# A change to a kernel

A Trainium2 kernel in raw Bass. Each change is traced through the code before it is run; then its result is given, and at the end why.

## The inputs

From the reference program:

~~~python
D_MODEL = 1024
BATCH = 1
SEQ = 1024
DEPTH = 1
N_MIXERS = 4
EPS = 1e-6
SB_HEADS = 16
SB_HEAD_DIM = D_MODEL // SB_HEADS
SB_WIDTH = SB_HEADS * SB_HEAD_DIM
SB_BLOCK = 128
HG_HEAD_DIM = 128
HG_WIDTH = D_MODEL
HG_HEADS = HG_WIDTH // HG_HEAD_DIM
HG_CHUNK = 64
M2_WIDTH = 2 * D_MODEL
M2_HEAD_DIM = 64
M2_HEADS = M2_WIDTH // M2_HEAD_DIM
M2_GROUPS = 8
M2_STATE = 128
M2_CONV = 4
M2_CHUNK = 128
M2_CONV_DIM = M2_WIDTH + 2 * M2_GROUPS * M2_STATE
M2_IN = M2_WIDTH + M2_CONV_DIM + M2_HEADS
RET_HEADS = 4
RET_QK_DIM = D_MODEL // RET_HEADS
RET_V_WIDTH = 2 * D_MODEL
RET_V_DIM = RET_V_WIDTH // RET_HEADS
RET_CHUNK = 128
RET_ROT_BASE = 10000.0
RET_IN = 2 * D_MODEL + 2 * RET_V_WIDTH
kernel_name = "hybrid_interleaved_sb_hgrn2_ssd_retention"
F32 = jnp.float32
_drawn_inputs = setup_inputs
def setup_inputs(seed: int = 0) -> dict:
    key = jax.random.key(seed)
    ks = jax.random.split(key, 24)
    nA, nB, nC, nD = (_layers_of(m) for m in range(N_MIXERS))
    def w(k, shape, fan_in):
        return jax.random.normal(k, shape, F32) * (fan_in ** -0.5)
    def gain(k, shape):
        return 1.0 + 0.02 * jax.random.normal(k, shape, F32)
    dt0 = jnp.exp(jax.random.uniform(ks[12], (nC, M2_HEADS), F32, math.log(1e-3), math.log(1e-1)))
    return {
        "x": jax.random.normal(ks[0], (BATCH, SEQ, D_MODEL), F32),
        "norm_g": gain(ks[1], (DEPTH, D_MODEL)),
        "sb_w_in": w(ks[2], (nA, D_MODEL, 4 * SB_WIDTH), D_MODEL),
        "sb_w_out": w(ks[3], (nA, SB_WIDTH, D_MODEL), SB_WIDTH),
        "hg_w_in": w(ks[4], (nB, D_MODEL, 4 * HG_WIDTH), D_MODEL),
        "hg_lb_logits": 0.5 * jax.random.normal(ks[5], (DEPTH, HG_WIDTH), F32),
        "hg_norm_g": gain(ks[6], (nB, HG_WIDTH)),
        "hg_w_out": w(ks[7], (nB, HG_WIDTH, D_MODEL), HG_WIDTH),
        "m2_w_in": w(ks[8], (nC, D_MODEL, M2_IN), D_MODEL),
        "m2_conv_w": w(ks[9], (nC, M2_CONV, M2_CONV_DIM), M2_CONV),
        "m2_conv_b": 0.02 * jax.random.normal(ks[10], (nC, M2_CONV_DIM), F32),
        "m2_dt_bias": dt0 + jnp.log(-jnp.expm1(-dt0)),
        "m2_a_log": jnp.log(jax.random.uniform(ks[13], (nC, M2_HEADS), F32, 1.0, 16.0)),
        "m2_d": gain(ks[14], (nC, M2_HEADS)),
        "m2_norm_g": gain(ks[15], (nC, M2_WIDTH)),
        "m2_w_out": w(ks[16], (nC, M2_WIDTH, D_MODEL), M2_WIDTH),
        "ret_w_in": w(ks[17], (nD, D_MODEL, RET_IN), D_MODEL),
        "ret_w_out": w(ks[18], (nD, RET_V_WIDTH, D_MODEL), RET_V_WIDTH),
        "final_g": gain(ks[19], (D_MODEL,)),
    }
def setup_inputs(seed=0):
    import zlib
    import numpy as np
    out = dict(_drawn_inputs(seed))
    spreads = {}
    factors = {'norm_g': 4.656, 'final_g': 2.838}
    for name, (base, spread) in spreads.items():
        noise = np.random.default_rng([zlib.crc32(name.encode()), seed]).standard_normal(out[name].shape)
        drawn = base * np.exp(spread * noise) if base else spread * noise
        out[name] = __import__('jax').numpy.asarray(drawn.astype(out[name].dtype))
    for name, factor in factors.items():
        out[name] = (out[name] * factor).astype(out[name].dtype)
    return out
~~~

## The kernel

This version passes the check below. Parts that the changes do not touch are left out, as marked.

~~~python
from contextlib import ExitStack
import concourse.bass as bass
from concourse import mybir
ALU = mybir.AluOpType
ACT = mybir.ActivationFunctionType
F32 = mybir.dt.float32
F32R = mybir.dt.float32r
BF16 = mybir.dt.bfloat16
P = 128
D = 1024
S = 1024
HEADS = 16
HD = D // HEADS
PAIRS = HEADS // 2
KB = D // P
HALF = 512
GQ = HALF // P
SLOTS = 16
EPS = 1e-6
MASKED = -1e30
SCALE = HD ** -0.5
UNITS0 = 3
T_PER_PAIR, AV_PER_PAIR = 26, 24
def plan(with_v):
    out, t, av = [], 0, 0
    for s in range(SLOTS):
# ... lines 27 to 29 left out
        hh, grp = ((1, 1), (0, 0), (0, 1), (1, 0))[s // 4]
        blocks = (2 * (s % 4), 2 * (s % 4) + 1) if grp else (s % 4,)
# ... lines 32 to 39 left out
def t_base(p):
    if isinstance(p, int) and p == PAIRS:
        return t_base(PAIRS - 1) + T_PER_PAIR - 2
    return T_PER_PAIR * p + (2 - FIRST_SKIPS)
def av_base(p):
    return AV_PER_PAIR * p - FIRST_SKIPS
def is_last(p):
    return isinstance(p, int) and p == PAIRS - 1
def is_tail(p):
    return isinstance(p, int) and p == PAIRS
def is_first(p):
    return isinstance(p, int) and p == 0
def wait(eng, sem, value):
    if not isinstance(value, int) or value > 0:
        eng.wait_ge(sem, value)
# ... lines 55 to 62 left out
def v_t_at(p, s):
    return None if isinstance(p, int) and p >= PAIRS - 1 else STEADY[s][0]
def proj_slots(p):
    return range(4) if is_last(p) else range(SLOTS)
def kind_of(p, s):
    return "g" if is_last(p) else "kvqg"[s // 4]
def evac_at(p, s):
    if s % 2 or is_tail(p) or (is_first(p) and s == 0):
        return None
    number = 2 * UNITS0 + 8 * p + s // 2 - 1
    if s == 0:
        return "g", 1, number
    return (kind_of(p, s - 1), ((s - 1) % 4) // 2, number) if (s - 1) in proj_slots(p) else None
def gate_at(p, s):
    evac = evac_at(p, s)
    if is_last(p) and s == 6:
        return 1, 2 * p + 1
    if not evac or evac[0] != "g" or (is_last(p) and s == 4):
# ... lines 81 to 90 stand in the diff
    with ExitStack() as ctx:
        def sb(name, shape, dt=F32):
            return ctx.enter_context(nc.sbuf_tensor(name, shape, dt))
        def ps(name, shape, dt=F32):
            return ctx.enter_context(nc.psum_tensor(name, shape, dt))
        def sem(name):
            return ctx.enter_context(nc.semaphore(name))
        hT = sb("hT", [P, 2, KB, S], F32R)
        arena = sb("arena", [P, 2, 4, 2 * S], F32R)
        w_split = sb("w_split", [P, 2, 2, KB, P], F32R)
        w_raw = sb("w_raw", [P, 2, HALF])
        a_g = [sb("a_group0", [P, GQ, HALF]), sb("a_group1", [P, GQ, S])]
        rest = sb("rest", [P, 2, S + 1])
        aT = sb("aT", [P, 2, 2, HALF], F32R)
        aT_pad = sb("aT_pad", [P, 2, 2 * P], F32R)
        stage = sb("stage", [P, 2, HALF])
# ... lines 107 to 110 left out
        ident_bf = sb("ident_bf", [P, P], BF16)
        mask_bf = sb("mask_bf", [P, P], BF16)
        g_col = sb("g_col", [P, KB])
        ssq = sb("ssq", [P, 2 * KB])
        rstd = sb("rstd", [P, KB])
# ... lines 116 to 118 left out
        x_blocks = ([a_g[1][:, b, :] for b in range(4)]
                    + [a_g[0][:, 2 * b:2 * b + 2, :].rearrange("p a n -> p (a n)") for b in range(2)]
                    + [rest[:, b, 0:S] for b in range(2)])
        def q_of(par, hh):
            return arena[:, par, 0, hh * S:(hh + 1) * S]
        def k_of(par, hh, swapped):
            return arena[:, par, 2 if swapped else 1, hh * S:(hh + 1) * S]
        def v_of(par):
            return arena[:, par, 3, :].rearrange("p (b x d) -> p b x d", b=KB, x=4)
        def w_out_of(half, hl):
            return arena[:, half, 2 * hl:2 * hl + 2, :].rearrange("p a (b n) -> p (a b) n", n=HALF)
        z_ps = [ps(f"z_ps{b}", [P, S]) for b in range(2)]
        t_ps = [ps(f"t_ps{b}", [P, HALF]) for b in range(2)]
        proj_ps = ps("proj_ps", [P, HALF])
        o_ps = ps("o_ps", [P, HALF])
        y_banks = [proj_ps] + [z[:, c:c + HALF] for z in z_ps for c in (0, HALF)]
        four_banks = y_banks[1:]
        x_loaded = [sem(f"x_loaded{b}") for b in range(KB)]
        g_loaded = sem("g_loaded")
        consts_ready = sem("consts_ready")
        x_squared = sem("x_squared")
        mean_ready = sem("mean_ready")
# ... lines 141 to 146 stand in the diff
        w_loaded = [sem(f"w_loaded{b}") for b in range(2)]
        w_hi = sem("w_hi")
        w_ready = sem("w_ready")
        proj_done = sem("proj_done")
        stage_ready = sem("stage_ready")
        qk_hi = sem("qk_hi")
        qk_split = sem("qk_split")
        gate_sig = sem("gate_sig")
        gate_ready = sem("gate_ready")
        k_swapped = sem("k_swapped")
        z_ready = sem("z_ready")
        rest_ready = sem("rest_ready")
        beta_ready = sem("beta_ready")
# ... lines 160 to 168 left out
        o_hi = sem("o_hi")
        o_lo = sem("o_lo")
        o_stored = sem("o_stored")
        o_loaded = [sem(f"o_loaded{b}") for b in range(PAIRS - 1)]
# ... lines 173 to 182 stand in the diff
        out_ready = sem("out_ready")
        stored = [sem(f"stored{b}") for b in range(2)]
# ... lines 185 to 190 stand in the diff
        def out_of(b):
            return [stage[:, 0, :], stage[:, 1, :]] if b % 2 else [oT[:, 0:HALF], oT[:, HALF:S]]
        def split_of(p, half):
            if is_tail(p):
                cols = slice(half * HALF, (half + 1) * HALF)
                return hT[:, 0, PAIRS - 1, cols], hT[:, 1, PAIRS - 1, cols]
            return o_split[:, 0, :], o_split[:, 1, :]
        def load_x_block(eng, b):
            eng.dma_start(x_blocks[b], x[b * P:(b + 1) * P, :]).then_inc(x_loaded[b], 16)
        def over_pairs(eng, slot, last_slot=6):
            for s in range(SLOTS):
                slot(0, 0, s)
            with eng.Fori(0, (PAIRS - 2) // 2) as two:
                for odd in range(2):
                    for s in range(SLOTS):
# ... lines 206 to 211 left out
        def _(sp):
            wo_v = w_out.rearrange("(b p) n -> b p n", p=P)
            def load_w(n, half, buf, columns):
                wait(sp, w_ready, n - 1)
                sp.dma_start(w_raw[:, buf, :], w_in[bass.ds(columns, 1), half, :, :]
                             .rearrange("a p n -> (a p) n")).then_inc(w_loaded[buf], 16)
            def swap_k(p, par):
                sp.wait_ge(qk_split, 4 * p + 2)
                wait(sp, z_ready, SLOTS * p - SLOTS)
                for hh in range(2):
                    for to in range(2):
                        sp.dma_start(k_of(par, hh, True)[HD * to:HD * to + HD, :].bitcast(F32),
                                     k_of(par, hh, False)[HD * (1 - to):HD * (1 - to) + HD, :].bitcast(F32)
                                     ).then_inc(k_swapped, 16)
# ... lines 226 to 236 left out
            def slot(p, par, s):
                if s % 4 < 2 and not (isinstance(p, int) and p >= PAIRS - 1):
                    m = s // 4
                    columns = p + (2 * KB + 1, 1, 3 * KB, KB + 2)[m]
                    load_w(2 * (UNITS0 + 1 + m) + 8 * p + s % 4, s % 4, s % 4, columns)
                if s in (3, 7) and not is_first(p) and not is_tail(p):
                    half = s // 4
                    sp.wait_ge(o_lo, 2 * p - 1 + half)
                    for dram, hl in ((o_hi_dram, 0), (o_lo_dram, 1)):
                        sp.dma_start(dram[bass.ds(p - 1, 1), :, half * HALF:(half + 1) * HALF]
                                     .rearrange("a p n -> (a p) n"),
                                     o_split[:, hl, :].bitcast(F32)).then_inc(o_stored, 16)
                if s == 5 and not (isinstance(p, int) and p >= PAIRS - 1):
                    swap_k(p + 1, 1 - par)
# ... lines 251 to 256 left out
            for p in (PAIRS - 3, PAIRS - 2):
                for s in range(SLOTS):
                    if p == PAIRS - 2 and s in (12, 13):
                        n = 2 * UNITS0 + 8 * (PAIRS - 1) + s % 4
                        load_w(n, s % 4, s % 4, 3 * KB + PAIRS - 1)
                    else:
                        slot(p, p % 2, s)
            slot(PAIRS - 1, 1, 3)
            def load_wo(n):
                wait(sp, w_ready, 2 * UNITS0 + 8 * (PAIRS - 1) + 2)
                wait(sp, wo_ready, n - 1)
                sp.dma_start(w_raw[:, n % 2, :], wo_v[n % KB, :, (n // KB) * HALF:(n // KB + 1) * HALF]
                             ).then_inc(wo_loaded[n % 2], 16)
            def load_o(b):
                for dram, hl in ((o_hi_dram, 0), (o_lo_dram, 1)):
                    sp.dma_start(hT[:, hl, b, :].bitcast(F32), dram[b]).then_inc(o_loaded[b], 16)
            load_wo(0)
# ... lines 274 to 295 stand in the diff
            sp.dma_start(rest[:, 1, 0:S], final_g.rearrange("(a n) -> a n", a=1).to_broadcast([P, S])
                         ).then_inc(fg_loaded, 16)
            for n in range(4):
                load_x(n)
            load_wo(KB)
            load_wo(KB + 1)
            for n in range(4, 2 * KB):
                if n + 6 < 2 * KB:
                    load_wo(n + 6)
                load_x(n)
        @block.tensor
        def _(pe):
            def project(ring, bank, half, b):
                for n, (wl, hl) in enumerate(((0, 0), (0, 1), (1, 0))):
                    mm = nc.tensor.matmul(bank[:, :], w_split[:, ring, wl, b, :],
                                          hT[:, hl, b, half * HALF:(half + 1) * HALF],
                                          start=(b == 0 and n == 0), stop=(b == KB - 1 and n == 2))
                return mm
            def transpose_v(t_index, t_bank, half_index, buf):
                pe.wait_ge(stage_ready, half_index + 1)
                wait(pe, t_lo, t_index - 1)
                for b in range(GQ):
                    last = nc.tensor.transpose(t_ps[t_bank][:, b * P:(b + 1) * P],
                                               stage[:, buf, b * P:(b + 1) * P], ident[:, :])
                last.then_inc(t_done, 1)
            def transpose_x(n):
# ... lines 322 to 328 stand in the diff
            pe.wait_ge(consts_ready, 3)
            for n in range(4):
                transpose_x(n)
            for h, (kind, half) in enumerate(PROLOGUE):
                unit = "kvq".index(kind)
                wait(pe, stage_ready, h - 1)
                for b in range(KB):
                    pe.wait_ge(xt_lo, KB * half + b + 1)
                    pe.wait_ge(w_ready, 2 * unit + b // 4 + 1)
                    mm = project(unit % 2, (proj_ps, o_ps)[h % 2], half, b)
                    if h < 2 and KB * h + b + 4 < 2 * KB:
                        transpose_x(KB * h + b + 4)
                mm.then_inc(proj_done, 1)
                if h in (2, 4):
                    transpose_v(h // 2 - 1, h // 2 - 1, h - 1, 1)
# ... lines 344 to 400 stand in the diff
                for t, av, ahh, grp, j in av_at(p, s):
                    apar = 1 - par if s < 5 else par
                    pe.wait_ge(t_lo, t_base(p) + t + 1)
                    if j == 0:
                        group = {1: -1, 5: 0, 9: 1, 13: 2}[s]
                        wait(pe, o_summed, 4 * p + group)
                    rel = max(0, j - GQ * grp)
                    for hl in range(2):
# ... lines 409 to 413 left out
                        mm = nc.tensor.matmul(o_ps[:, c:HALF], v_of(apar)[:, j, 2 * ahh:2 * ahh + 2, :]
# ... lines 415 to 417 left out
                    mm.then_inc(av_done, 1)
                for t, av, thh, grp, j in units_at(p, s):
                    wait(pe, t_lo, t_base(p) + t - 1)
                    if j == 0:
                        pe.wait_ge(a_ready, SLOTS * p + (0 if s < 4 else 4 * (s // 4)))
                    for i2 in range(max(0, j - GQ * grp), GQ):
                        last = nc.tensor.transpose(t_ps[t % 2][:, i2 * P:(i2 + 1) * P],
                                                   a_g[grp][:, i2, j * P:(j + 1) * P], ident[:, :])
                    last.then_inc(t_done, 1)
# ... lines 427 to 434 stand in the diff
        def _(act):
            for b in range(0, KB, 2):
                load_x_block(act, b)
            act.wait_ge(consts_ready, 3)
            def root(cols, ready, count):
                act.wait_ge(ready, count)
                nc.scalar.activation(rstd[:, cols], ssq[:, cols], ACT.Sqrt, scale=1.0 / D,
                                     bias=eps_col[:, :]).then_inc(root_ready, 1)
            nc.scalar.activation(newton[:, 0:1], eps_col[:, :], ACT.Sqrt).then_inc(table_loaded, 1)
            def square_x(n, b):
                act.wait_ge(x_loaded[b], 16)
                wait(act, x_squared, n)
                nc.scalar.activation(oT[:, :], x_blocks[b], ACT.Square,
                                     accum_out=ssq[:, b:b + 1]).then_inc(x_squared, 1)
            def hi_x(n):
                half, b = n // KB, n % KB
                act.wait_ge(xt_done, n + 1)
                nc.scalar.activation(hT[:, 0, b, half * HALF:(half + 1) * HALF], four_banks[n % 4][:, :],
                                     ACT.Copy, scale=g_col[:, b:b + 1]).then_inc(xt_hi, 1)
# ... lines 454 to 456 left out
            root(slice(0, 4), x_squared, 2)
            for n, b in enumerate((4, 5, 6, 7)):
                square_x(2 + n, b)
            root(slice(4, 8), x_squared, 6)
            act.wait_ge(g_loaded, 16)
            def v_hi(par, half, t_index, t_bank):
                act.wait_ge(t_done, t_index + 1)
                nc.scalar.activation(v_of(par)[:, GQ * half:GQ * half + GQ, 0:4:3, :],
                                     t_ps[t_bank][:, :].rearrange("p (b x d) -> p b x d", b=GQ, x=2),
                                     ACT.Copy).then_inc(t_hi, 1)
            def to_stage(bank, h, buf):
# ... lines 468 to 473 stand in the diff
                    act.wait_ge(qk_split, h // 2)
                if h in (3, 5):
                    act.wait_ge(t_done, h // 2)
                to_stage((proj_ps, o_ps)[h % 2], h, h % 2)
# ... lines 478 to 482 left out
            def slot(p, par, s):
                evac = evac_at(p, s)
                if evac:
                    kind, half, h = evac
                    if kind == "g" and not is_last(p) or kind == "g" and s == 0:
                        act.wait_ge(qk_split, 4 * p + (4 if s == 0 else 7 + half))
                    elif kind == "v":
                        act.wait_ge(qk_split, 4 * p + 5 + half)
                    elif kind == "q":
                        act.wait_ge(t_done, t_base(p) + STEADY[8 if half else 6][0] + 1)
                    elif is_first(p):
                        act.wait_ge(qk_split, 3 + half)
                    else:
                        act.wait_ge(gate_ready, 2 * p - 1 + half)
                    to_stage(proj_ps, h, half)
                if gate_at(p, s):
                    half, number = gate_at(p, s)
                    act.wait_ge(stage_ready, 2 * UNITS0 + 8 * (PAIRS - 1) + 2 if is_last(p) and s == 6 else evac[2] + 1)
                    wait(act, o_gated, number - 1)
                    nc.scalar.activation(gate[:, half * HALF:(half + 1) * HALF], stage[:, half, :],
                                         ACT.Sigmoid).then_inc(gate_sig, 1)
                if s % 4 == 1 and av_at(p, s - 1) and (not is_tail(p) or s < 9):
                    _, av, ohh, grp, _ = av_at(p, s - 1)[-1]
                    act.wait_ge(av_done, av_base(p) + av + 1)
                    if ohh == 0:
                        wait(act, o_lo, 2 * p - 1 + grp)
                    rows = slice(HD * ohh, HD * ohh + HD)
                    other = slice(HD - HD * ohh, 2 * HD - HD * ohh)
                    nc.scalar.activation(oT[rows, grp * HALF:(grp + 1) * HALF], o_ps[other, :],
                                         ACT.Copy).then_inc(o_shift, 1)
                for t, av, _, grp, j in (units_at(p, s - 1) if s else av_at(p, 0)):
                    rel = max(0, j - GQ * grp)
                    act.wait_ge(t_done, t_base(p) + t + 1)
                    wait(act, av_done, av_base(p) + av - 1)
                    to = aT_pad[:, 0, P:2 * P] if rel == GQ - 1 else aT[:, av % 2, 0, rel * P:HALF]
                    nc.scalar.activation(to, t_ps[t % 2][:, rel * P:HALF], ACT.Copy).then_inc(t_hi, 1)
                if s in (2, 6) and not is_first(p):
                    half = s // 4
                    act.wait_ge(o_gated, 2 * p - 1 + half)
                    if not is_tail(p):
                        wait(act, o_stored, 64 * (p - 1) + 32 * half)
                    nc.scalar.activation(split_of(p, half)[0], oT[:, half * HALF:(half + 1) * HALF],
                                         ACT.Copy).then_inc(o_hi, 1)
                if is_tail(p):
                    return
                hh, i = s // 8, s % 8
                width, grp = P * (i + 1), i // GQ
                act.wait_ge(z_ready, SLOTS * p + s + 1)
                wait(act, a_ready, SLOTS * p + s - 1)
                nc.scalar.activation(rest[:, s % 2, S - width:S], z_ps[s % 2][:, 0:width], ACT.Sigmoid,
                                     scale=-SCALE).then_inc(rest_ready, 1)
                nc.scalar.activation(a_g[grp][:, i % GQ, 0:width], z_ps[s % 2][:, 0:width], ACT.Sigmoid,
                                     scale=SCALE).then_inc(beta_ready, 1)
                if v_t_at(p, s) is not None:
# ... lines 537 to 545 stand in the diff
                    b = n - KB
                    root(slice(b, b + 1), ssq_summed, b + 1)
                    for half in range(2):
                        act.wait_ge(out_ready, 2 * b + half + 1)
                        cols = slice(half * HALF, (half + 1) * HALF)
                        act.dma_start(out[b * P:(b + 1) * P, cols], out_of(b)[half]).then_inc(stored[b % 2], 16)
# ... lines 552 to 554 left out
        def _(dve):
            def split_hi_w(ring, part):
                nc.vector.tensor_copy(w_split[:, ring, 0, 4 * part:4 * part + 4, :],
                                      w_raw[:, part, :].rearrange("p (b n) -> p b n", b=4)).then_inc(w_hi, 1)
            def rsqrt(cols, n):
                r, m, t = rstd[:, cols], mean_sq[:, cols], newton[:, cols]
                nc.vector.tensor_scalar(m, ssq[:, cols], 1.0 / D, EPS, ALU.mult, ALU.add).then_inc(mean_ready, 1)
                dve.wait_ge(root_ready, n + 1)
                nc.vector.reciprocal(r, r).then_inc(rstd_ready, 1)
                dve.wait_ge(mean_ready, n + 1)
                dve.wait_ge(rstd_ready, 5 * n + 1)
                nc.vector.tensor_tensor(t, r, r, ALU.mult).then_inc(rstd_ready, 1)
                dve.wait_ge(rstd_ready, 5 * n + 2)
                nc.vector.tensor_tensor(t, t, m, ALU.mult).then_inc(rstd_ready, 1)
                dve.wait_ge(rstd_ready, 5 * n + 3)
                nc.vector.tensor_scalar(t, t, -0.5, 1.5, ALU.mult, ALU.add).then_inc(rstd_ready, 1)
                dve.wait_ge(rstd_ready, 5 * n + 4)
                nc.vector.tensor_tensor(r, r, t, ALU.mult).then_inc(rstd_ready, 1)
                dve.wait_ge(rstd_ready, 5 * n + 5)
            nc.vector.memset(aT_pad[:, :, 0:P].bitcast(F32), 0.0)
            nc.vector.memset(eps_col[:, :], EPS)
            nc.vector.memset(rest[:, :, S:S + 1], 1.0).then_inc(consts_ready, 1)
            def square_x(n, b):
                dve.wait_ge(x_loaded[b], 16)
# ... lines 579 to 587 stand in the diff
                half, b = n // KB, n % KB
                cols = slice(half * HALF, (half + 1) * HALF)
                dve.wait_ge(xt_hi, n + 1)
                nc.vector.scalar_tensor_tensor(hT[:, 1, b, cols], four_banks[n % 4][:, :], g_col[:, b:b + 1],
                                               hT[:, 0, b, cols].bitcast(F32), ALU.mult, ALU.subtract
                                               ).then_inc(xt_lo, 1)
            def next_w(n):
                dve.wait_ge(w_loaded[n % 2], 16 * (n // 2 + 1))
                split_hi_w((n // 2) % 2, n % 2)
            square_x(0, 1)
            square_x(1, 3)
# ... lines 599 to 614 stand in the diff
                for hh in range(2):
                    rows = slice(HD * hh, HD * hh + HD)
                    to = q_of(par, hh) if kind == "q" else k_of(par, hh, False)
                    last = nc.vector.tensor_copy(to[rows, cols], stage[rows, buf, :])
                last.then_inc(qk_hi, 1)
                dve.wait_ge(qk_hi, count)
                for hh in range(2):
                    rows = slice(HD * hh, HD * hh + HD)
                    other = slice(HD - HD * hh, 2 * HD - HD * hh)
                    to = q_of(par, hh) if kind == "q" else k_of(par, hh, False)
                    last = nc.vector.tensor_tensor(to[other, cols], stage[rows, buf, :],
                                                   to[rows, cols].bitcast(F32), ALU.subtract)
                last.then_inc(qk_split, 1)
            def v_lo(par, half, t_index, t_bank):
                dve.wait_ge(t_hi, t_index + 1)
                blocks = slice(GQ * half, GQ * half + GQ)
# ... lines 631 to 638 left out
            for h, (kind, half) in enumerate(PROLOGUE):
# ... lines 640 to 643 left out
                if h in (2, 3):
                    dve.wait_ge(proj_done, h + 1)
                    next_w(2 * h)
                    next_w(2 * h + 1)
            def wo_hi_part(n):
                dve.wait_ge(wo_loaded[n % 2], 16 * (n // 2 + 1))
                dve.wait_ge(av_done, AV_PER_PAIR * (PAIRS - 1 + n // KB))
                nc.vector.tensor_copy(w_out_of(n // KB, 0)[:, n % KB, :], w_raw[:, n % 2, :]).then_inc(wo_hi, 1)
            def slot(p, par, s):
# ... lines 653 to 658 left out
                if gate_at(p, s):
# ... lines 660 to 662 left out
                    nc.vector.tensor_tensor(gate[:, cols], stage[:, half, :], gate[:, cols], ALU.mult
                                            ).then_inc(gate_ready, 1)
# ... lines 665 to 672 left out
                for t, av, _, grp, j in (units_at(p, s - 1) if s else av_at(p, 0)):
                    rel = max(0, j - GQ * grp)
                    dve.wait_ge(t_hi, t_base(p) + t + 1)
# ... lines 676 to 681 left out
                if s in (2, 6) and not is_first(p):
# ... lines 683 to 685 left out
                    nc.vector.tensor_tensor(lo, oT[:, half * HALF:(half + 1) * HALF], hi.bitcast(F32),
                                            ALU.subtract).then_inc(o_lo, 1)
                if is_tail(p):
                    return
                width = P * (s % 8 + 1)
                span = rest[:, s % 2, S - 1:(S - 1 - width if width < S else None):-1]
                dve.wait_ge(rest_ready, SLOTS * p + s + 1)
                nc.vector.tensor_tensor_scan(span, span, span, 1.0, ALU.mult, ALU.bypass
                                             ).then_inc(scan_done, 1)
                if v_t_at(p, s) is not None:
                    t = v_t_at(p, s)
                    v_lo(1 - par, s // 8, t_base(p) + t, t % 2)
                if s % 4 in (1, 2) and not is_last(p):
                    part = s % 4 - 1
                    unit = UNITS0 + 4 * p + s // 4 + 1
# ... lines 701 to 735 stand in the diff
            nc.gpsimd.memset(ident[:, :], 0.0)
            nc.gpsimd.memset(mask_bf[:, :], 0.0)
            nc.gpsimd.memset(ident_bf[:, :], 0.0).then_inc(zeros_ready, 1)
            pool.wait_ge(zeros_ready, 1)
            for t in (ident, ident_bf):
                last = nc.gpsimd.affine_select(out=t[:, :], in_=t[:, :], compare_op=ALU.not_equal, fill=1.0,
                                               base=0, pattern=[[-1, P]], channel_multiplier=1)
            nc.gpsimd.affine_select(out=mask_bf[:, :], in_=mask_bf[:, :], compare_op=ALU.is_gt, fill=MASKED,
                                    base=0, pattern=[[-1, P]], channel_multiplier=1).then_inc(consts_ready, 2)
            def lo_w(n, ring, part):
                pool.wait_ge(w_hi, n + 1)
# ... lines 747 to 757 stand in the diff
                if s in (1, 5) and not is_first(p):
                    half = s // 4
                    pool.wait_ge(o_summed, 4 * p - 1 + half)
                    pool.wait_ge(gate_ready, 2 * p - 1 + half)
                    cols = slice(half * HALF, (half + 1) * HALF)
                    nc.gpsimd.tensor_tensor(oT[:, cols], oT[:, cols], gate[:, cols], ALU.mult
                                            ).then_inc(o_gated, 1)
                if is_tail(p):
                    return
                i = s % 8
                width = P * (i + 1)
                a = a_g[i // GQ][:, i % GQ, 0:width]
                pool.wait_ge(beta_ready, SLOTS * p + s + 1)
                pool.wait_ge(scan_done, SLOTS * p + s + 1)
                nc.gpsimd.tensor_tensor(a, a, rest[:, s % 2, S + 1 - width:S + 1], ALU.mult
                                        ).then_inc(a_ready, 1)
# ... lines 774 to 784 stand in the diff
    from concourse.bass_utils import run_bass_kernel_spmd as _run
    nc = _bacc.Bacc("TRN2", target_bir_lowering=False, num_devices=1)
    arrays = {
        "x": inputs["x"].reshape(S, D),
# ... lines 789 to 800 left out
~~~

## The check

Each version is built for the chip and then run in the instruction-level simulator with its race detector on. The run must end, and the outputs must be finite and agree with the reference within bounds. A version can fail by a data race, a semaphore race, a deadlock, NaN or inf, wrong values, a read of memory that it has not written, or a refusal by the build. The simulator fills memory that was never written with NaN and refuses most reads of bytes that still belong to an earlier tile. The race detector takes semaphore waits and drains, with what follows from them, as order. Queue order serves between TensorE's matmuls and transposes, except in the row-tile case below; on another engine it does not order a compute instruction's write after an earlier compute instruction's read, whatever the distance. It also counts as data races, when nothing orders them, two engines on one PSUM bank and 32-partition quadrant, reads included; two matmuls from different row tiles of one tiling mode into one bank and quadrant; and two Pool instructions in which different Q7 cores both read or both write the same 16 partitions, the cores being counted from each operand's start partition. A wait on an engine's compute instruction covers its earlier compute instructions. Most reads of SBUF or PSUM bytes last written under another tensor's name are refused, padding included.

## Change 1, to the kernel above

~~~diff
--- before.py
+++ after.py
@@ -81,10 +81,15 @@
         return None
     return evac[1], 2 * p - 1 if s == 0 else 2 * p + evac[1]
 PROLOGUE = (("k", 0), ("v", 0), ("k", 1), ("v", 1), ("q", 0), ("q", 1))
-EARLY_TILES = 5
-EARLY = [(n, b) for n in range(EARLY_TILES) for b in range(PAIRS - 1)]
-EARLY_BY_SLOT = {(PAIRS - 1, 12): 2, (PAIRS - 1, 13): 2, (PAIRS - 1, 14): 2, (PAIRS - 1, 15): 1}
+BANKS = 5
+PARTIAL_TILES = 2
+ORDER = [*range(PARTIAL_TILES, KB), *range(PARTIAL_TILES), *range(KB, 2 * KB)]
+EARLY = [(n, b) for n in [*range(PARTIAL_TILES), *ORDER[:BANKS]] for b in range(PAIRS - 1)]
+EARLY_BY_SLOT = {(PAIRS - 1, s): n for s, n in zip(range(8, 16), (2, 2, 2, 1, 4, 3, 3, 3))}
 EARLY_BY_SLOT |= {(PAIRS, s): 4 for s in range(5)}
+X_COUNT = [sum(ORDER[m] >= PARTIAL_TILES for m in range(at % 4, at + 1, 4)) for at in range(2 * KB)]
+PARTIAL_SLOTS = (11, 13)
+WO_BY_SLOT = {5: (0,), 6: (1,), 7: (2,), 8: (3, 4), 9: (5, 6), 10: (7,)}
 def stick_breaking_layer(nc, x, norm_g, w_in, w_out, final_g, out):
     o_hi_dram = nc.dram_tensor("o_hi_scratch", [PAIRS, P, S], F32).ap()
     o_lo_dram = nc.dram_tensor("o_lo_scratch", [PAIRS, P, S], F32).ap()
@@ -141,6 +146,7 @@
         root_ready = sem("root_ready")
         rstd_ready = sem("rstd_ready")
         x_scaled = sem("x_scaled")
+        x_scaled_act = sem("x_scaled_act")
         xt_done = sem("xt_done")
         xt_hi = sem("xt_hi")
         xt_lo = sem("xt_lo")
@@ -173,10 +179,14 @@
         wo_loaded = [sem(f"wo_loaded{b}") for b in range(2)]
         wo_hi = sem("wo_hi")
         wo_ready = sem("wo_ready")
+        xs_loaded = [sem(f"xs_loaded{n}") for n in range(PARTIAL_TILES)]
+        partial_done = sem("partial_done")
+        partial_sum = sem("partial_sum")
         y_done = sem("y_done")
         y_sum = sem("y_sum")
         y_squared = sem("y_squared")
         ssq_summed = sem("ssq_summed")
+        y_weighted = sem("y_weighted")
         zeros_ready = sem("zeros_ready")
         xr_loaded = [sem(f"xr_loaded{b}") for b in range(4)]
         fg_loaded = sem("fg_loaded")
@@ -185,6 +195,10 @@
         table_loaded = sem("table_loaded")
         x_squared_dve = sem("x_squared_dve")
         block = ctx.enter_context(nc.Block())
+        def wo_lo_part(engine, n):
+            engine.tensor_tensor(w_out_of(n // KB, 1)[:, n % KB, :], w_raw[:, n % 2, :],
+                                 w_out_of(n // KB, 0)[:, n % KB, :].bitcast(F32), ALU.subtract
+                                 ).then_inc(wo_ready, 1)
         y_half = a_g[1][:, :, :].rearrange("p a (b n) -> p (a b) n", b=2)
         def y_of(n):
             return y_half[:, n, :] if n < KB else gate[:, (n % 2) * HALF:(n % 2 + 1) * HALF]
@@ -274,22 +288,31 @@
             load_wo(1)
             sp.wait_ge(proj_done, 2 * UNITS0 + 8 * (PAIRS - 1) + 2)
             sp.wait_ge(o_stored, 64 * (PAIRS - 2))
-            for b in range(PAIRS - 2):
-                load_o(b)
+            load_o(0)
+            load_o(1)
             load_wo(2)
+            load_o(2)
             load_wo(3)
             slot(PAIRS - 1, 1, 7)
+            load_o(3)
             load_wo(4)
+            load_o(4)
             load_wo(5)
+            load_o(5)
+            load_wo(6)
             sp.wait_ge(o_stored, 64 * (PAIRS - 1))
             load_o(PAIRS - 2)
-            load_wo(6)
             load_wo(7)
+            sp.wait_ge(gate_ready, 2 * PAIRS)
+            for n in range(PARTIAL_TILES):
+                sp.dma_start(stage[:, n, :], x[n * P:(n + 1) * P, 0:HALF]).then_inc(xs_loaded[n], 16)
             def load_x(n):
                 wait(sp, y_sum, n - 3)
                 if n == 0:
                     sp.wait_ge(t_done, t_base(PAIRS))
-                b, nh = n % KB, n // KB
+                if ORDER[n] < PARTIAL_TILES:
+                    return
+                b, nh = ORDER[n] % KB, ORDER[n] // KB
                 sp.dma_start(a_g[0][:, n % 4, :], x[b * P:(b + 1) * P, nh * HALF:(nh + 1) * HALF]
                              ).then_inc(xr_loaded[n % 4], 16)
             sp.wait_ge(a_ready, SLOTS * PAIRS)
@@ -322,7 +345,10 @@
                 half, b = n // KB, n % KB
                 wait(pe, xt_lo, n - 3)
                 for i in range(4):
-                    pe.wait_ge(x_scaled, 4 * half + i + 1)
+                    if half and i >= 2:
+                        pe.wait_ge(x_scaled_act, i - 1)
+                    else:
+                        pe.wait_ge(x_scaled, 4 * half + i + 1)
                     last = nc.tensor.transpose(four_banks[n % 4][:, i * P:(i + 1) * P],
                                                x_blocks[4 * half + i][:, b * P:(b + 1) * P], ident[:, :])
                 last.then_inc(xt_done, 1)
@@ -344,57 +370,73 @@
             early = list(EARLY)
             def project_out(n, b):
                 nh, tokens = n // KB, slice((n % KB) * P, (n % KB + 1) * P)
-                if n % KB == 0:
-                    pe.wait_ge(wo_ready, n + b + 1)
-                if n == 0 and b < PAIRS - 1:
+                at = ORDER.index(n)
+                partial = n < PARTIAL_TILES and b < PAIRS - 1
+                last = PAIRS - 2 if partial else KB - 1
+                first = PAIRS - 1 if n < PARTIAL_TILES and not partial else 0
+                if n == 0 and partial or n == ORDER[0] and b == KB - 1 or n == KB:
+                    pe.wait_ge(wo_ready, n // KB * KB + b + 1)
+                if n == 0 and partial:
                     pe.wait_ge(o_loaded[b], 32)
-                if n == 0 and b == PAIRS - 1:
+                if n == ORDER[0] and b == PAIRS - 1:
                     pe.wait_ge(o_lo, 2 * PAIRS)
-                if b == 0:
-                    if n == 0:
+                if b == first:
+                    if n == 0 and partial:
                         pe.wait_ge(stage_ready, 2 * UNITS0 + 8 * (PAIRS - 1) + 2)
-                    elif n < EARLY_TILES:
+                    elif partial or at == 0:
+                        pe.wait_ge(partial_sum, n)
+                    elif at < BANKS:
                         pe.wait_ge(beta_ready, SLOTS * PAIRS)
-                    wait(pe, y_sum, n - EARLY_TILES + 1)
+                    else:
+                        pe.wait_ge(y_sum, at - BANKS + 1)
+                bank = proj_ps if partial else y_banks[at % BANKS]
                 for m, (ol, wl) in enumerate(((0, 0), (0, 1), (1, 0))):
-                    mm = nc.tensor.matmul(y_banks[n % EARLY_TILES][:, :], hT[:, ol, b, tokens],
-                                          w_out_of(nh, wl)[:, b, :],
-                                          start=(b == 0 and m == 0), stop=(b == KB - 1 and m == 2))
+                    mm = nc.tensor.matmul(bank[:, :], hT[:, ol, b, tokens], w_out_of(nh, wl)[:, b, :],
+                                          start=(b == first and m == 0), stop=(b == last and m == 2))
+                if partial and b == last:
+                    mm.then_inc(partial_done, 1)
                 return mm
-            def slot(p, par, s):
+            def scores(p, par, s):
                 hh, i = s // 8, s % 8
                 width = P * (i + 1)
-                if not is_tail(p):
-                    if s == 0:
-                        pe.wait_ge(qk_split, 4 * p + 4)
-                        pe.wait_ge(k_swapped, 64 * p + 64)
-                        if is_first(p):
-                            pe.wait_ge(xt_lo, 2 * KB)
-                    wait(pe, beta_ready, SLOTS * p + s - 1)
-                    z = z_ps[s % 2]
-                    q = q_of(par, hh)[:, i * P:(i + 1) * P]
-                    for c in range(0, width, HALF):
-                        n = max(min(width - c, HALF), 2 * P)
-                        diagonal = c + HALF >= width
-                        for swapped in (False, True):
-                            mm = nc.tensor.matmul(z[:, c:c + n], q, k_of(par, hh, swapped)[:, c:c + n],
-                                                  start=not swapped, stop=swapped and not diagonal)
-                    mm = nc.tensor.matmul(z[:, i * P:(i + 1) * P], ident_bf[:, :], mask_bf[:, :],
-                                          start=False, stop=True)
-                    mm.then_inc(z_ready, 1)
-                    if v_t_at(p, s) is not None:
-                        t = v_t_at(p, s)
-                        transpose_v(t_base(p) + t, t % 2, 2 * UNITS0 + 8 * p + 2 + (s == 8), int(s == 8))
-                if not is_tail(p) and s in proj_slots(p):
-                    half, part = (s % 4) // 2, s % 2
-                    if half == 0:
-                        pe.wait_ge(w_ready, 2 * UNITS0 + 8 * p + 2 * (s // 4) + part + 1)
-                    if part == 0:
-                        pe.wait_ge(stage_ready, 2 * UNITS0 + 8 * p + s // 2)
-                    for b in range(4 * part, 4 * part + 4):
-                        mm = project((UNITS0 + s // 4) % 2, proj_ps, half, b)
-                    if part == 1:
-                        mm.then_inc(proj_done, 1)
+                if s == 0:
+                    pe.wait_ge(qk_split, 4 * p + 4)
+                    pe.wait_ge(k_swapped, 64 * p + 64)
+                    if is_first(p):
+                        pe.wait_ge(xt_lo, 2 * KB)
+                wait(pe, beta_ready, SLOTS * p + s - 1)
+                z = z_ps[s % 2]
+                q = q_of(par, hh)[:, i * P:(i + 1) * P]
+                for c in range(0, width, HALF):
+                    n = max(min(width - c, HALF), 2 * P)
+                    diagonal = c + HALF >= width
+                    for swapped in (False, True):
+                        mm = nc.tensor.matmul(z[:, c:c + n], q, k_of(par, hh, swapped)[:, c:c + n],
+                                              start=not swapped, stop=swapped and not diagonal)
+                mm = nc.tensor.matmul(z[:, i * P:(i + 1) * P], ident_bf[:, :], mask_bf[:, :],
+                                      start=False, stop=True)
+                mm.then_inc(z_ready, 1)
+                if v_t_at(p, s) is not None:
+                    t = v_t_at(p, s)
+                    transpose_v(t_base(p) + t, t % 2, 2 * UNITS0 + 8 * p + 2 + (s == 8), int(s == 8))
+            def project_part(p, s):
+                half, part = (s % 4) // 2, s % 2
+                if half == 0:
+                    pe.wait_ge(w_ready, 2 * UNITS0 + 8 * p + 2 * (s // 4) + part + 1)
+                if part == 0:
+                    pe.wait_ge(stage_ready, 2 * UNITS0 + 8 * p + s // 2 - (is_first(p) and s == 0))
+                for b in range(4 * part, 4 * part + 4):
+                    mm = project((UNITS0 + s // 4) % 2, proj_ps, half, b)
+                if part == 1:
+                    mm.then_inc(proj_done, 1)
+            def slot(p, par, s):
+                if is_first(p) and s == 0:
+                    project_part(p, s)
+                    scores(p, par, s)
+                elif not is_tail(p):
+                    scores(p, par, s)
+                    if s in proj_slots(p):
+                        project_part(p, s)
                 if isinstance(p, int):
                     for _ in range(EARLY_BY_SLOT.get((p, s), 0)):
                         project_out(*early.pop(0))
@@ -427,8 +469,8 @@
             over_pairs(pe, slot, 4)
             while early:
                 project_out(*early.pop(0))
-            for n in range(2 * KB):
-                for b in range(PAIRS - 1 if n < EARLY_TILES else 0, KB):
+            for n in ORDER:
+                for b in range(PAIRS - 1 if n in [*ORDER[:BANKS], *range(PARTIAL_TILES)] else 0, KB):
                     mm = project_out(n, b)
                 mm.then_inc(y_done, 1)
         @block.scalar
@@ -468,6 +510,11 @@
                 act.wait_ge(proj_done, h + 1)
                 nc.scalar.activation(stage[:, buf, :], bank[:, :], ACT.Copy).then_inc(stage_ready, 1)
             for n in range(KB):
+                if n == 4:
+                    act.wait_ge(rstd_ready, 10)
+                    for b in (6, 7):
+                        nc.scalar.activation(x_blocks[b], x_blocks[b], ACT.Copy, scale=rstd[:, b:b + 1]
+                                             ).then_inc(x_scaled_act, 1)
                 hi_x(n)
             for h, (kind, half) in enumerate(PROLOGUE):
                 if h in (2, 4):
@@ -537,9 +584,9 @@
                     t = v_t_at(p, s)
                     v_hi(1 - par, s // 8, t_base(p) + t, t % 2)
             over_pairs(act, slot)
-            for n in range(2 * KB):
-                act.wait_ge(y_sum, n + 1)
-                wait(act, y_squared, n)
+            for at, n in enumerate(ORDER):
+                act.wait_ge(y_sum, at + 1)
+                wait(act, y_squared, at)
                 nc.scalar.activation(rest[:, 0, 0:HALF], y_of(n), ACT.Square, accum_out=ssq[:, n:n + 1]
                                      ).then_inc(y_squared, 1)
                 if n >= KB:
@@ -579,9 +626,8 @@
                 wait(dve, x_squared_dve, n)
                 nc.vector.tensor_tensor_reduce(gate[:, :], x_blocks[b], x_blocks[b], 1.0, 0.0, ALU.mult, ALU.add,
                                                ssq[:, b:b + 1]).then_inc(x_squared_dve, 1)
-            def scale_x(half):
-                rsqrt(slice(4 * half, 4 * half + 4), half)
-                for b in range(4 * half, 4 * half + 4):
+            def scale_x(blocks):
+                for b in blocks:
                     nc.vector.tensor_scalar(x_blocks[b], x_blocks[b], rstd[:, b:b + 1], None,
                                             ALU.mult).then_inc(x_scaled, 1)
             def lo_x(n):
@@ -599,16 +645,19 @@
             dve.wait_ge(table_loaded, 1)
             dve.wait_ge(x_squared_dve, 2)
             dve.wait_ge(x_squared, 2)
-            scale_x(0)
+            rsqrt(slice(0, 4), 0)
+            scale_x(range(4))
             next_w(0)
             next_w(1)
+            dve.wait_ge(x_squared, 6)
+            rsqrt(slice(4, 8), 1)
             dve.wait_ge(g_loaded, 16)
             for n in range(KB):
                 lo_x(n)
-                if n in (1, 3):
-                    next_w(2 + n // 2)
-            dve.wait_ge(x_squared, 6)
-            scale_x(1)
+                if n == 3:
+                    scale_x((4, 5))
+                if n in (5, 7):
+                    next_w(n // 2)
             def split_heads(kind, par, half, h, buf, count):
                 dve.wait_ge(stage_ready, h + 1)
                 cols = slice(half * HALF, (half + 1) * HALF)
@@ -701,35 +750,52 @@
                     dve.wait_ge(proj_done, 2 * unit - 2)
                     dve.wait_ge(w_loaded[part], 16 * unit + 16)
                     split_hi_w((UNITS0 + 1 + s // 4) % 2, part)
-                if is_last(p) and 5 <= s < 5 + KB:
-                    wo_hi_part(s - 5)
+                if is_last(p):
+                    for n in WO_BY_SLOT.get(s, ()):
+                        wo_hi_part(n)
+                        dve.wait_ge(wo_hi, n + 1)
+                        wo_lo_part(nc.vector, n)
+                if is_last(p) and s in PARTIAL_SLOTS:
+                    n = PARTIAL_SLOTS.index(s)
+                    dve.wait_ge(partial_done, n + 1)
+                    dve.wait_ge(xs_loaded[n], 16)
+                    nc.vector.tensor_tensor(stage[:, n, :], proj_ps[:, :], stage[:, n, :], ALU.add
+                                            ).then_inc(partial_sum, 1)
             over_pairs(dve, slot)
-            for n in range(2 * KB):
+            for at, n in enumerate(ORDER):
                 b = n % KB
                 if n < KB:
-                    wo_hi_part(KB + n)
-                dve.wait_ge(y_done, n + 1)
-                dve.wait_ge(xr_loaded[n % 4], 16 * (n // 4 + 1))
-                wait(dve, y_squared, n - 1)
-                if n >= KB + 2:
-                    dve.wait_ge(out_ready, 2 * (n - KB) - 2)
-                nc.vector.tensor_tensor(y_of(n), y_banks[n % EARLY_TILES][:, :], a_g[0][:, n % 4, :], ALU.add
+                    wo_hi_part(KB + at)
+                dve.wait_ge(y_done, at + 1)
+                if n < PARTIAL_TILES:
+                    addend = stage[:, n, :]
+                else:
+                    dve.wait_ge(xr_loaded[at % 4], 16 * X_COUNT[at])
+                    addend = a_g[0][:, at % 4, :]
+                if n >= KB:
+                    wait(dve, y_squared, n - 1)
+                    if n >= KB + 2:
+                        dve.wait_ge(out_ready, 2 * (n - KB) - 2)
+                nc.vector.tensor_tensor(y_of(n), y_banks[at % BANKS][:, :], addend, ALU.add
                                         ).then_inc(y_sum, 1)
                 if n < KB:
                     continue
+                if b == 0:
+                    dve.wait_ge(fg_loaded, 16)
                 dve.wait_ge(y_squared, n + 1)
-                r = rstd[:, b:b + 1]
                 nc.vector.tensor_tensor(ssq[:, b:b + 1], ssq[:, b:b + 1], ssq[:, n:n + 1], ALU.add
                                         ).then_inc(ssq_summed, 1)
                 dve.wait_ge(ssq_summed, b + 1)
+                for half in range(2):
+                    nc.vector.tensor_tensor(y_of(b + KB * half), y_of(b + KB * half),
+                                            rest[:, 1, half * HALF:(half + 1) * HALF], ALU.mult
+                                            ).then_inc(y_weighted, 1)
                 rsqrt(slice(b, b + 1), 2 + b)
-                if b == 0:
-                    dve.wait_ge(fg_loaded, 16)
+                dve.wait_ge(y_weighted, 2 * b + 2)
                 wait(dve, stored[b % 2], 32 * (b // 2))
                 for half in range(2):
-                    nc.vector.scalar_tensor_tensor(out_of(b)[half], y_of(b + KB * half), r,
-                                                   rest[:, 1, half * HALF:(half + 1) * HALF],
-                                                   ALU.mult, ALU.mult).then_inc(out_ready, 1)
+                    nc.vector.tensor_scalar(out_of(b)[half], y_of(b + KB * half), rstd[:, b:b + 1], None,
+                                            ALU.mult).then_inc(out_ready, 1)
         @block.gpsimd
         def _(pool):
             pool.dma_start(g_col[:, :], norm_g).then_inc(g_loaded, 16)
@@ -747,11 +813,6 @@
                 to = w_split[:, ring, :, 4 * part:4 * part + 4, :]
                 nc.gpsimd.tensor_tensor(to[:, 1], w_raw[:, part, :].rearrange("p (b n) -> p b n", b=4),
                                         to[:, 0].bitcast(F32), ALU.subtract).then_inc(w_ready, 1)
-            def lo_wo(n):
-                pool.wait_ge(wo_hi, n + 1)
-                nc.gpsimd.tensor_tensor(w_out_of(n // KB, 1)[:, n % KB, :], w_raw[:, n % 2, :],
-                                        w_out_of(n // KB, 0)[:, n % KB, :].bitcast(F32), ALU.subtract
-                                        ).then_inc(wo_ready, 1)
             for n in range(2 * UNITS0 + 2):
                 lo_w(n, (n // 2) % 2, n % 2)
             def slot(p, par, s):
@@ -774,11 +835,10 @@
                 if s % 4 in (1, 2) and not is_last(p):
                     n = 2 * (UNITS0 + 4 * p + s // 4 + 1) + s % 4 - 1
                     lo_w(n, (UNITS0 + 1 + s // 4) % 2, s % 4 - 1)
-                if is_last(p) and 5 <= s < 5 + KB:
-                    lo_wo(s - 5)
             over_pairs(pool, slot)
             for n in range(KB, 2 * KB):
-                lo_wo(n)
+                pool.wait_ge(wo_hi, n + 1)
+                wo_lo_part(nc.gpsimd, n)
 def kernel(**inputs):
     import numpy as _np
     import concourse.bacc as _bacc
~~~

### Trace

1. Hunks in order.
 - Constants: five `BANKS`, two `PARTIAL_TILES`, `ORDER` = 2..7,0,1,8..15, new `EARLY` lists, `X_COUNT`, `WO_BY_SLOT`.
 - Semaphores: `x_scaled_act`, `xs_loaded`, `partial_done`, `partial_sum`, `y_weighted`; shared `wo_lo_part`.
 - SP: `load_o`/`load_wo` interleaved; x tiles 0 and 1 go into `stage`; `load_x` skips them.
 - PE: `transpose_x` waits, `project_out`, slot 0 of pair 0 reordered, final loop over `ORDER`.
 - ACT: scales x blocks 6 and 7; final loop over `ORDER`.
 - DVE: earlier second `rsqrt`, scaling of 4 and 5, w_out low parts, partial sums, separate `final_g` multiply.
 - Pool: low parts 0..7 removed.

2. Prologue scaling. Can ACT overwrite blocks 6 and 7 before its own squares have read them? `root(slice(4, 8), x_squared, 6)` made ACT wait for all six squares, and `act.wait_ge(rstd_ready, 10)` follows the second `rsqrt` (5n+5 with n=1). DVE waits `x_squared` 6 before writing 4 and 5. PE for half 1 waits `x_scaled` 5, 6 and `x_scaled_act` 1, 2, and each counter has one producer. Ordered.

3. Is there a prologue cycle? DVE's `rsqrt` needs `root_ready` 2, which ACT issues before any `hi_x`. `scale_x((4, 5))` follows `lo_x(3)`, which needs only `hi_x(3)`, before ACT's stop at n=4. PE reaches `transpose_x(8)` at h=0, b=4, after transposes 4..7, so `lo_x(7)` and `next_w(3)` can run. `n // 2` for n=5, 7 gives 2 and 3, as before. h=1 then finds `w_ready` 3 and 4. No cycle.

4. Slot 0 of pair 0. `project_part` now precedes `scores`, with `stage_ready` 6-1=5. h=4 filled `proj_ps` and its evacuation is the fifth; h=5 used `o_ps`. Is hT complete without the `xt_lo` 16 wait? The prologue's own `xt_lo` waits ran up to 16. `w_ready` 7 is part n=6, ring 1, and ring (3+0)%2=1. For later pairs the subtracted term is False, so the count is the old one. Closed.

5. w_out on DVE. Slots 5..10 handle n=0; 1; 2; 3,4; 5,6; 7. Each part waits `wo_hi` n+1 before the low part reads it, and `av_done` 168 stands in `wo_hi_part` before arena half 0 is overwritten. The operands are two SBUF inputs at partition 0, legal on VectorE. SP's `load_wo(n)` waits `wo_ready` n-1, so buffer n%2 is free. Could Pool's increments 9..16 mix with DVE's 1..8? Pool first waits `wo_hi` 9, which covers the earlier DVE instructions. No semaphore race.

6. SP against DVE and PE in the last pair. `load_wo(2)` needs `wo_ready` 1 (DVE slot 5); `load_wo(3)` needs slot 6; slot 7's store needs `o_lo` 14, produced in slot 6. `load_wo(4)`, `(5)`, `(6)` need 3, 4, 5, from slots 7, 8, 8, where n=4 needs only the fourth load. `load_o(6)` needs `o_stored` 448 = 7*64, all issued above. `load_wo(7)` needs `wo_ready` 6 from slot 9. PE units: slot 8 needs 1, 2; slot 9 needs 3, 4; slot 10 needs 5, 6; slot 11 needs 7, each from an earlier DVE slot. No loop closes.

7. Partial tiles. Tile 0's seven units end at PE slot 11 (2+2+2+1), giving `partial_done` 1. DVE at slot 11 waits for it and `xs_loaded[0]`, adds into `stage[:, 0, :]`, and gives `partial_sum` 1. Tile 1 starts at slot 12 behind that count, takes 4+3 units, and DVE slot 13 gives 2. Tile 2 starts in slot 14 behind `partial_sum` 2. Does DVE read `proj_ps` while PE writes the bank? The Trainium skill's PSUM page makes that a collision; these waits keep PE out between done and sum. The first use waits `stage_ready` 64, after the last ACT evacuation. DVE's wait in slot 11 comes after its scan, whose scores PE issued earlier in the same slot, so PE is not held by it.

8. Who owns `stage` when SP loads x? SP waits `gate_ready` 16, the last gate multiply (half 1, number 15, slot 6), by which both `stage` halves have been read. DVE waits 16 per buffer on separate semaphores. The later addend read at positions 6 and 7 follows `partial_sum` 2 → PE → `y_done`. Output block 1 rewrites `stage` after `y_squared`, which follows those `y_sum` increments. Bytes and order hold.

9. Accumulation and banks. Partial: start at b=0, stop at b=6; remainder for tiles 0 and 1: first=last=7, a fresh start. Tiles 2..6 use banks 0..4 with `beta_ready` 128 before the z banks; the early list is 49 units, with 20 by slot 15, 20 in tail slots and 9 after. Position 5 (tile 7) waits `y_sum` 1 for bank 0; position 6 (tile 0) waits 2 for bank 1; position 15 waits 11 for bank 0. Tile 2 at b=7 waits `wo_ready` 8 and `o_lo` 16, which precede all later uses. Tile 8 waits 9..16. The values add up to the whole sum.

10. Loads for the final loop. Positions 6 and 7 skip the DMA, so `X_COUNT` is 1 at 6 and 2 at 10, matching real increments. `load_x(n)` still waits `y_sum` n-3 before reuse. `load_wo(12)` is issued at n=6 after only `y_sum` 2, while DVE needs it at position 4. `KB + at` gives 8..15 because the first eight positions are all below `KB`. No stall.

11. Final scaling. Is the in-place weight multiply a race with ACT's square? `y_squared` n+1 is waited first and covers both halves. `y_weighted` 2b+2 precedes the read, and `rsqrt` ends with its own wait. `fg_loaded` is waited at b=0. The gate half at n=10 waits `out_ready` 2. The dropped `y_squared` wait for n<8 guarded nothing: the sums write each `y_half` slot once. Old readers of `a_g[1]` precede `y_done` 1. ACT's `root` write to rstd comes after its prologue scale reads through many PE handshakes. Closed.

12. Weighing. Some DVE, SP and tail lines are left out, but the changed protocols close on printed lines. The riskiest new access is the DVE read of `proj_ps` between accumulations, closed by `pe.wait_ge(partial_sum, n)`. The forecast is a pass.

Verdict before the run: it passes the check (chance of passing: 87 in 100).

### Result

The version passed the check.

## Why change 1 passed

A near version deadlocked:

~~~text
DeadlockException: Deadlock detected!
simulate(): machine quiescent with 43 timeline(s) still parked — deadlock:
  core 0 I-2776: parked on SemWait { wait: SyncWait { sync_type: semaphore, id: 159, ant_name: Some("partial_sum"), wait_mode: sem_ge_imm, wait_value: Some(1), wait_reg: None }, receive_overhead_ns: 29 }
  core 0 I-2798: parked on Devi
~~~

From that version to this one:

~~~diff
--- before.py
+++ after.py
@@ -86,8 +86,8 @@
 ORDER = [*range(PARTIAL_TILES, KB), *range(PARTIAL_TILES), *range(KB, 2 * KB)]
 EARLY = [(n, b) for n in [*range(PARTIAL_TILES), *ORDER[:BANKS]] for b in range(PAIRS - 1)]
-EARLY_BY_SLOT = {(PAIRS - 1, s): n for s, n in zip(range(8, 16), (2, 2, 2, 2, 3, 3, 3, 3))}
+EARLY_BY_SLOT = {(PAIRS - 1, s): n for s, n in zip(range(8, 16), (2, 2, 2, 1, 4, 3, 3, 3))}
 EARLY_BY_SLOT |= {(PAIRS, s): 4 for s in range(5)}
 X_COUNT = [sum(ORDER[m] >= PARTIAL_TILES for m in range(at % 4, at + 1, 4)) for at in range(2 * KB)]
-PARTIAL_SLOTS = (12, 14)
+PARTIAL_SLOTS = (11, 13)
 WO_BY_SLOT = {5: (0,), 6: (1,), 7: (2,), 8: (3, 4), 9: (5, 6), 10: (7,)}
 def stick_breaking_layer(nc, x, norm_g, w_in, w_out, final_g, out):
~~~

The riskiest place is the handshake over `proj_ps` in the last pair. PE's partial tile waits `partial_sum`, and DVE produces it in its own slot stream, behind scans that need PE's scores up to the same slot. From the code, DVE reaches its add in slot s only after `dve.wait_ge(rest_ready, SLOTS * p + s + 1)`, which needs PE's `scores` of slot s.

Here the counts 2+2+2+1 finish tile 0's seven units in slot 11, and `PARTIAL_SLOTS = (11, 13)` puts the add in that slot. Tile 1's first unit comes in slot 12, after `scores`. Its 4+3 units end in slot 13, where DVE adds again, and tile 2 begins in slot 14 with `partial_sum` 2.

The near version had counts 2,2,2,2, so slot 11 held an eighth unit, tile 1's first, waiting `partial_sum` 1. With slots (12, 14), DVE would give that only after the scan of slot 12, whose scores PE had not issued. The parked wait on `partial_sum` with value 1 is that PE instruction: only tile 1's first unit waits for that count. The rule comes from the code: a wait must not precede, on its own queue, work that its producer needs.

On a chip. No chip run of this version is shown, and a pass in the simulator leaves that open.

The trace in hindsight. The forecast was right. Step 7 decided it: it counted 2+2+2+1 and 4+3, and noted that DVE's wait follows a scan whose scores PE issues "earlier in the same slot". It spells this out for slot 11; slot 13 works the same way.

Step 6 has one false count: "n=4 needs only the fourth load". It needs `load_wo(4)`, the fifth load from 0, with `wo_loaded[0]` at 16*(4//2+1) = 48, the third load into that buffer. The conclusion stands, since `load_wo(4)` waits `wo_ready` 3, from DVE slot 7.

The left-out DVE, SP and tail lines that step 12 mentions did no harm in this run.

To carry over. When work in a slotted schedule waits for another engine's sum, check that the producer's slot needs no work that the waiting queue issues after that wait; recount units per slot against the slot of each sum.
